# A change to a kernel

A Trainium2 kernel in raw Bass. Each change is traced through the code before it is run; then its result is given, and at the end why.

## The inputs

From the reference program:

~~~python
D_MODEL = 1024
BATCH = 1
SEQ = 256
DEPTH = 2
N_BRANCH = 4
MIX_W = D_MODEL // N_BRANCH
HEAD_DIM = 64
CONV_A_K = 31
NA_HEADS = MIX_W // HEAD_DIM
NA_ROWS = 8
NA_COLS = 16
GRID_W = 64
DIL_HEADS = MIX_W // HEAD_DIM
DIL_PAIRS = ((128, 1), (512, 4), (2048, 16))
SWA_Q_HEADS = MIX_W // HEAD_DIM
SWA_KV_HEADS = SWA_Q_HEADS // 2
SWA_WINDOW = 128
Q_BLOCK = 128
ROPE_THETA = 500000.0
ROPE_DIMS = HEAD_DIM // 4
D_FF = 2816
FFN_CONV_K = 3
EPS = 1e-6
NEG_INF = -1e30
IN_SIZES = (
    N_BRANCH * D_MODEL,
    2 * MIX_W,
    3 * NA_HEADS * HEAD_DIM,
    3 * DIL_HEADS * HEAD_DIM,
    SWA_Q_HEADS * HEAD_DIM,
    2 * SWA_KV_HEADS * HEAD_DIM,
)
N_IN = sum(IN_SIZES)
IN_SPLITS = [int(s) for s in np.cumsum(IN_SIZES)[:-1]]
DEPTH_2 = 1
CHUNK = 128
SSD_INNER = D_MODEL
SSD_HEADDIM = 64
SSD_HEADS = SSD_INNER // SSD_HEADDIM
SSD_GROUPS = 2
SSD_STATE = 128
SSD_CONV = 4
SSD_CONV_DIM = SSD_INNER + 2 * SSD_GROUPS * SSD_STATE
LRU_WIDTH = D_MODEL
LRU_BLOCKS = 4
def setup_inputs(seed=0):
    out = dict(first_inputs(seed))
    for name, value in second_inputs(seed + 1).items():
        if name != "x":
            out[name + "_2"] = value
    return out
def setup_inputs(seed=0):
    import zlib
    import numpy as np
    out = dict(_drawn_inputs(seed))
    spreads = {}
    factors = {'g_mix': 3.23,
     'gate_b': 8.0,
     'a_conv_b': 4.246,
     'a_ln_g': 3.628,
     'a_ln_b': 8.0,
     'na_qn': 8.0,
     'na_kn': 8.0,
     'na_rpb': 3.077,
     'dil_qn': 8.0,
     'dil_kn': 8.0,
     'swa_qn': 8.0,
     'swa_kn': 8.0,
     'swa_sink': 8.0,
     'ffn_conv_b': 4.457,
     'norm_mix_2': 3.556,
     'ssd_conv_b_2': 5.661,
     'ssd_norm_2': 29.068,
     'lru_conv_b_2': 8.386,
     'lru_b_a_2': 35.22,
     'lru_b_i_2': 50.322,
     'norm_ffn_2': 14.743,
     'ffn_conv_b_2': 21.062,
     'norm_final_2': 23.243,
     'ssd_d_2': 64.0}
    for name, (base, spread) in spreads.items():
        noise = np.random.default_rng([zlib.crc32(name.encode()), seed]).standard_normal(out[name].shape)
        drawn = base * np.exp(spread * noise) if base else spread * noise
        out[name] = __import__('jax').numpy.asarray(drawn.astype(out[name].dtype))
    for name, factor in factors.items():
        out[name] = (out[name] * factor).astype(out[name].dtype)
    return out
~~~

## The kernel

This version passes the check below. Parts that the changes do not touch are left out, as marked.

~~~python
from contextlib import ExitStack, contextmanager
import numpy as np
import concourse.bass as bass
from concourse import mybir
F32 = mybir.dt.float32
F32R = mybir.dt.float32r
ALU = mybir.AluOpType
ACT = mybir.ActivationFunctionType
AX = mybir.AxisListType.X
P = 128
T = 256
D = 1024
CH = D // P
DEPTH = 2
EPS = 1e-6
NEG = -1e30
RING = 4
HD = 64
ROPE = 16
NG1 = 4
QKT = 11
VT = 5
TAPS = 31
# ... lines 24 to 26 left out
GROUP_KEYS = ((2, 1), (1, 2), (0, 2))
# ... lines 28 to 36 stand in the diff
PAD1 = -UNITS1 % RING
# ... lines 38 to 46 stand in the diff
    (8, 10, 512, 64, 6), (9, 10, 512, 64, 7)]
def columns(widths):
    at, out = 0, {}
    for name, w in widths:
# ... lines 51 to 57 stand in the diff
RET_H = 4
# ... lines 59 to 76 left out
        self.n, self.loops, self.n_loops, self.last = {}, [], 0, None
    def value(self, sem, role, back=0):
        v = self.n.get((sem.name, role), 0) - back
        for reg, loop in self.loops:
            per = self.per_trip.get((loop, sem.name, role), 0)
            if per:
                v = reg * per + v
        return v
    def skip(self, sem, k=1, role="wait"):
        self.n[(sem.name, role)] = self.n.get((sem.name, role), 0) + k * STEP.get(sem.name, 1)
    def next(self, sem, k=1, role="wait"):
        self.skip(sem, k, role)
        return self.value(sem, role)
    def inc(self, sem, k=1):
        self.skip(sem, k, "made")
        self.last = sem
        return k * STEP.get(sem.name, 1)
    def made(self, sem, back=0):
        return self.value(sem, "made", back)
# ... lines 96 to 99 left out
        before = dict(self.n)
# ... lines 101 to 108 left out
def program(nc, t, per_trip, found, blocks=3):
    with ExitStack() as ctx:
        def sb(name, n, dt=F32):
            return ctx.enter_context(nc.sbuf_tensor(name, [P, n], dt))
        def signal(name, step=1):
            sem = ctx.enter_context(nc.semaphore(name))
            STEP[sem.name] = step
            return sem
        raw = [sb(f"raw{s}", D) for s in range(RING)]
        w_hi = [sb(f"w_hi{s}", D, F32R) for s in range(RING)]
        w_lo = [sb(f"w_lo{s}", D, F32R) for s in range(RING)]
        both = sb("both", 2 * CH * T, F32R)
        h_hi, h_lo = (both, 0), (both, 1)
        y_hi, y_lo = sb("y_hi", 2 * CH * T, F32R), sb("y_lo", 2 * CH * T, F32R)
# ... lines 123 to 125 left out
        common = sb("common", NK0)
# ... lines 127 to 133 left out
        arena = sb("arena", max(NA1, NA2))
# ... lines 135 to 138 left out
        prm = sb("prm", max(NP1, NP2))
        psum = ctx.enter_context(nc.psum_tensor("psum", [P, 8 * 512], F32))
        def a1(name, lo, n):
            return arena[:, A1[name] + lo:A1[name] + lo + n]
        def a2(name, lo, n, parts=P, table=A2):
            lo = lo + table[name]
            return arena[0:parts, lo:lo + n] if isinstance(lo, int) else arena[0:parts, bass.ds(lo, n)]
        def ar(name, lo, n, parts=P):
            return a2(name, lo, n, parts, A2R)
        def c2(name, lo, n, parts=P):
            return a2("consts", K2[name] + lo, n, parts)
        def p2(name, lo=0, n=1, parts=P):
            lo = lo + P2[name]
            return prm[0:parts, lo:lo + n] if isinstance(lo, int) else prm[0:parts, bass.ds(lo, n)]
        def seg(h):
# ... lines 154 to 159 stand in the diff
            heads = 2 * GROUP_TILES[g]
            return a1("gates", 16 * T, 1024).rearrange("p (r h d) -> p r h d", r=2, d=HD)[:, :, 0:heads]
# ... lines 162 to 165 left out
        def gain_rows(at, n=1):
# ... lines 167 to 169 left out
        def bank(b, lo=0, n=512):
            return psum[:, b * 512 + lo:b * 512 + lo + n]
        def tok(buf, half, lo=0, n=D):
            return buf[:, half * D + lo:half * D + lo + n]
        def slot(s):
            return bank(4 + s, 0, T)
        def turned_chunk(c, lo=0, n=T):
# ... lines 177 to 183 left out
        def raw_chunk(c, slots, lo=0, n=T):
# ... lines 185 to 187 left out
        def merged_turned(pair, c, lo=0, n=T):
            return bank(4 + pair[c % 2], c // 2 % 2 * T + lo, n)
        result = arena[:, 2 * CH * T:3 * CH * T]
        ident, ones, ones256 = (common[:, K0[n]:K0[n] + P] for n in ("ident", "ones", "ones256"))
        def part_of(buf, c, lo, n):
            whole, part = buf
            return whole[:, (2 * c + part) * T + lo:(2 * c + part) * T + lo + n]
        def chunk(buf, c, n=1):
            if isinstance(buf, tuple):
                return part_of(buf, c, 0, T)
            return buf[:, c * T:(c + n) * T] if isinstance(c, int) else buf[:, bass.ds(c * T, n * T)]
        raw_full = [signal(f"raw_full{s}", 16) for s in range(RING)]
        hi_ready, lo_ready = signal("hi_ready"), signal("lo_ready")
        unit_done = signal("unit_done")
        slot_free = signal("slot_free")
        act_free = signal("act_free")
# ... lines 204 to 210 stand in the diff
        acc_done = signal("acc_done")
# ... lines 212 to 223 left out
        yhi_ready, ylo_ready = signal("yhi_ready"), signal("ylo_ready")
        mixf_ready = signal("mixf_ready")
        fhi_ready, flo_ready = signal("fhi_ready"), signal("flo_ready")
# ... lines 227 to 229 left out
        conv_done, a_ready, at_ready, m2_ready, root_ready, root_out = (
            signal(n) for n in ("conv_done", "a_ready", "at_ready", "m2_ready", "root_ready", "root_out"))
# ... lines 232 to 245 left out
        branch_out, mt_ready, mhi_ready, mlo_ready = (signal(n) for n in ("branch_out", "mt_ready", "mhi_ready", "mlo_ready"))
        merged_ready, result_dve, result_act = signal("merged_ready"), signal("result_dve"), signal("result_act")
# ... lines 248 to 251 left out
        def _(sp):
# ... lines 253 to 259 left out
            def load_group(at, u, s):
# ... lines 261 to 267 left out
                unit = t["units"][at + first:at + first + step * (n - 1) + 1:step, :, lo:lo + D // n].rearrange("u p c -> p u c")
                sp.dma_start(raw[s][:, :].rearrange("p (u c) -> p u c", u=n), unit).then_inc(raw_full[s], d.inc(raw_full[s]))
            def load(index, s):
                sp.wait_ge(hi_ready, d.next(hi_ready))
                sp.wait_ge(lo_ready, d.next(lo_ready))
                unit = t["units"][index] if isinstance(index, int) else t["units"][bass.ds(index, 1)].rearrange("a p c -> p (a c)")
                sp.dma_start(raw[s][:, :], unit).then_inc(raw_full[s], d.inc(raw_full[s]))
            for s in range(RING):
                load_group(0, RING + s, s)
            sp.dma_start(ck("cos", 0, NK1 - K1["cos"]), t["consts1"][:, K1["cos"]:]).then_inc(consts1_full, d.inc(consts1_full))
            for layer in range(DEPTH):
# ... lines 279 to 293 stand in the diff
                    load(u + layer * PAD1, u % RING)
# ... lines 295 to 300 left out
            def load_columns(first, k, s):
# ... lines 302 to 305 left out
                sp.dma_start(raw[s][:, :].rearrange("p (u c) -> p u c", u=4), unit).then_inc(raw_full[s], d.inc(raw_full[s]))
# ... lines 307 to 337 left out
        def _(act):
            d = Desk(act, "act", per_trip, found)
            units_hi = [0]
            def high(n=1):
                for _ in range(n):
                    if not d.loops and d.n.get((hi_ready.name, "made"), 0) >= total_units:
                        return
                    s = units_hi[0] % RING
                    units_hi[0] += 1
                    act.wait_ge(raw_full[s], d.next(raw_full[s]))
                    act.wait_ge(unit_done, d.next(unit_done, 1, "slot"))
                    act.activation(w_hi[s][:, :], raw[s][:, :], ACT.Copy).then_inc(hi_ready, d.inc(hi_ready))
# ... lines 350 to 426 left out
            def turned_scores(h):
                act.wait_ge(pt_ready, d.next(pt_ready))
                act.activation(a1("pts", h * 512, 512), bank(2), ACT.Copy).then_inc(pts_ready, d.inc(pts_ready))
            def y_high(p):
                act.wait_ge(o_ready, d.next(o_ready))
                act.activation(chunk(y_hi, PIECES[p][4]), bank(3, T, T), ACT.Copy).then_inc(yhi_ready, d.inc(yhi_ready))
            d.skip(unit_done, RING)
            act.dma_start(prm[:, :], t["params1"][0]).then_inc(params_full, d.inc(params_full))
            act.wait_ge(init, d.next(init))
            for layer in range(DEPTH):
                def load_params1():
                    if layer == 0:
                        high()
# ... lines 440 to 450 stand in the diff
                    high()
                    act.wait_ge(unit_done, d.next(unit_done))
                    act.activation(a1("sg", k * T, T), slot(2 + k), ACT.Sigmoid).then_inc(sg_ready, d.inc(sg_ready))
                act.activation(small[:, 57:58], small[:, 60:61], ACT.Sqrt)
                def spread_gains():
                    act.wait_ge(gain_out, d.next(gain_out))
                    if layer == 0:
                        act.wait_ge(consts1_full, 16)
                        act.wait_ge(gain_out, d.next(gain_out))
                        act.activation(ck("hstat", 0, 4 * ROPE), bank(2, 6 * HD, 4 * ROPE), ACT.Copy).then_inc(act_own, d.inc(act_own))
# ... lines 461 to 484 left out
                def turned_tiles(b, j, n):
                    act.wait_ge(qt_ready, d.next(qt_ready))
                    act.activation(a1("qk", j * T, n * T), bank(b, 0, n * T), ACT.Copy).then_inc(qk_ready, d.inc(qk_ready))
                high(4)
                spread_gains()
                for g in range(3):
# ... lines 491 to 493 left out
                    if g:
                        at = GROUP_AT[g - 1]
                        turned_tiles(0, at, 2)
# ... lines 497 to 524 stand in the diff
                        act.activation(a1("sg", 0, 2 * T), a1("conv", 0, 2 * T), ACT.Square).then_inc(sq_ready, d.inc(sq_ready))
                    if p == LN_AT + 2:
                        act.wait_ge(var_ready, d.next(var_ready))
                        act.activation(rows[:, :], bank(3, 0, T), ACT.Copy).then_inc(var_out, d.inc(var_out))
# ... lines 529 to 541 stand in the diff
                    else:
                        for k in range(2):
                            act.wait_ge(hf_ready, d.next(hf_ready))
                            act.activation(a1("sg", k * T, T), a1("conv", k * T, T), ACT.Silu,
                                           bias=prm[:, P1["ln_b"] + k:P1["ln_b"] + k + 1]).then_inc(act_own, d.inc(act_own))
# ... lines 547 to 585 stand in the diff
                    copy_low(k)
                def middle(j, b, k):
                    act.wait_ge(sum_ready, d.next(sum_ready))
                    cols = P1["ffn"] + 4 * k
                    at = (lambda o: prm[:, bass.ds(j * 8 + (cols + o), 1)])
                    act.activation(pre[:, (2 * b + k) * T:(2 * b + k + 1) * T], slot(2 * b + k), ACT.Identity,
                                   scale=at(1), bias=at(3)).then_inc(pre_ready, d.inc(pre_ready))
# ... lines 593 to 640 left out
            def next_slot():
                slots[0] += 1
                return (slots[0] - 1) % RING
# ... lines 644 to 893 left out
        def _(pe):
            d = Desk(pe, "pe", per_trip, found)
            n_units, n_slots = [0], [0]
            def next_slot():
                s = n_slots[0] % RING
                n_slots[0] += 1
                return s
            def mm3(out, hi, lo, r_hi, r_lo, start, stop, **kw):
                pe.matmul(out, hi, r_hi, start=start, stop=False, **kw)
                pe.matmul(out, lo, r_hi, start=False, stop=False, **kw)
                return pe.matmul(out, hi, r_lo, start=False, stop=stop, **kw)
            def blocks_of(w, k):
                return w[:, k * P:(k + 1) * P]
            def unit():
                s = n_units[0] % RING
                n_units[0] += 1
                pe.wait_ge(lo_ready, d.next(lo_ready))
                return s
            def linear_unit(src_hi, src_lo, first=None, free=slot_free):
                s = unit()
                o = slot(next_slot())
                if free is not None:
                    pe.wait_ge(free, d.next(free))
                for c in range(CH):
                    if first is not None:
                        pe.wait_ge(first, d.next(first))
                    last = mm3(o, blocks_of(w_hi[s], c), blocks_of(w_lo[s], c), chunk(src_hi, c), chunk(src_lo, c),
                               c == 0, c == CH - 1)
                last.then_inc(unit_done, d.inc(unit_done))
# ... lines 923 to 994 left out
                        at = A1["qk"] + TILE_AT[q_tile] * T + r * P
                        ak = A1["qk"] + TILE_AT[k_tile] * T
# ... lines 997 to 1019 left out
            def last_two_turning(hi, lo, c, ready):
                pair = []
                spare[:] = [(n_slots[0] + 2) % RING, (n_slots[0] + 3) % RING]
                def piece(half, g, k):
                    at, cols = (c + k) * T + half * P, slice(g * 512, (g + 1) * 512)
                    return mm3(bank(2 * half + g), hi[:, at:at + P], lo[:, at:at + P], w_hi[pair[k]][:, cols], w_lo[pair[k]][:, cols],
                               False, k == 1, skip_group_check=True)
                for half, g in ((0, 0), (0, 1), (1, 0)):
                    for k in range(2):
                        if half == g == 0:
                            pair.append(unit())
                            pe.wait_ge(ready, d.next(ready))
                        last = piece(half, g, k)
                    last.then_inc(acc_done, d.inc(acc_done))
                pe.wait_ge(slot_free, d.value(slot_free, "wait", -RING))
                pe.wait_ge(x_ready, d.next(x_ready, 2))
                turn_raw(0, range(CH))
                piece(1, 1, 0).then_inc(unit_done, d.inc(unit_done))
                pe.wait_ge(x_ready, d.next(x_ready))
                turn_raw(1, range(4)).then_inc(turned, d.inc(turned))
                piece(1, 1, 1).then_inc(unit_done, d.inc(unit_done))
# ... lines 1041 to 1084 left out
            for layer in range(DEPTH):
# ... lines 1086 to 1089 left out
                def group_unit(g, part):
                    s = unit()
                    if part == 0:
                        free = slot_free if g < 2 else act_free
                        pe.wait_ge(free, d.next(free, 2))
                        next_slot(), next_slot()
                    for half in range(2):
                        for c in range(2):
                            at = 2 * part + c, half * P, P
# ... lines 1099 to 1103 left out
                def turn_tiles(g, tiles, b):
                    for k, j in enumerate(tiles):
# ... lines 1106 to 1113 stand in the diff
                last.then_inc(gain_out, d.inc(gain_out))
# ... lines 1115 to 1130 left out
                pe.wait_ge(act_free, d.value(act_free, "wait", -1))
# ... lines 1132 to 1135 left out
                for p in range(len(PIECES)):
                    more = p + 1 < len(PIECES)
                    fill()
                    if p == 0:
# ... lines 1140 to 1145 stand in the diff
                        scores(p + 1)
                    fill()
                    if p:
                        pe.wait_ge(yhi_ready, d.next(yhi_ready))
                        pe.wait_ge(ylo_ready, d.next(ylo_ready))
# ... lines 1151 to 1155 left out
                        pe.wait_ge(var_out, d.next(var_out))
# ... lines 1157 to 1164 stand in the diff
                    if p == LN_AT:
                        for k in range(2):
                            last = pe.matmul(bank(3, 0, T), ones256, a1("conv", k * T, T), start=(k == 0), stop=(k == 1))
                        last.then_inc(mean_ready, d.inc(mean_ready))
                    if p == LN_AT + 1:
                        pe.wait_ge(sq_ready, d.next(sq_ready))
                        for k in range(2):
# ... lines 1172 to 1211 stand in the diff
            linear_unit(h_hi, h_lo, hlo_ready)
# ... lines 1213 to 1432 left out
        def _(dve):
# ... lines 1434 to 1522 left out
                        dve.tensor_scalar(bank(3, k * T, T), u, prm[:, w:w + 1], prm[:, P1["conv_b"] + k:P1["conv_b"] + k + 1], ALU.mult, ALU.add)\
# ... lines 1524 to 1561 left out
                dve.tensor_tensor(a1("sc", (2 * (p % 2) + h) * 512, 512).rearrange("p (r k) -> p r k", r=2), bank(h).rearrange("p (r k) -> p r k", r=2),
                                  small[:, c + 4:c + 6].to_broadcast([P, 2, T]), ALU.mult).then_inc(sc_ready, d.inc(sc_ready))
# ... lines 1564 to 1583 left out
            for layer in range(DEPTH):
                norm(P1["g_mix"], new_params=True)
                for k in range(2):
                    dve.wait_ge(sg_ready, d.next(sg_ready))
                    lo = k * (T + TAPS - 1) + TAPS // 2
# ... lines 1589 to 1595 stand in the diff
                        i = next(taps, None)
# ... lines 1597 to 1605 left out
                def rope(g):
# ... lines 1607 to 1622 left out
                    for half in range(2):
                        dve.wait_ge(vec, d.made(vec, 1))
                        dve.tensor_tensor(whole[half], whole[half], other[half], ALU.add).then_inc(vec, d.inc(vec))
                def keys(g):
                    first, n_keys = GROUP_KEYS[g][0], 2 * GROUP_KEYS[g][1]
                    dve.wait_ge(vec, d.made(vec))
                    for half in range(2):
                        part = group_bank(g, half)[:, first * P:first * P + n_keys * HD].rearrange("p (h d) -> p h d", d=HD)
# ... lines 1631 to 1636 stand in the diff
                dve.wait_ge(gain_ready, d.next(gain_ready))
# ... lines 1638 to 1651 left out
                for p in range(len(PIECES)):
                    if p + 1 < len(PIECES):
                        softmax_scores(p + 1)
                    else:
                        dve.wait_ge(sd_ready, d.next(sd_ready))
                        dve.reciprocal(rstd[:, :], rows[:, :]).then_inc(vec, d.inc(vec))
                        dve.wait_ge(d.last, d.made(d.last))
# ... lines 1659 to 1664 stand in the diff
                        dve.wait_ge(yhi_ready, d.next(yhi_ready))
                        dve.tensor_tensor(chunk(y_lo, 0, 2), a1("sg", 0, 2 * T), chunk(y_hi, 0, 2).bitcast(F32), ALU.subtract)\
                            .then_inc(ylo_ready, d.inc(ylo_ready))
# ... lines 1668 to 1670 left out
                    if p == LN_AT:
                        dve.wait_ge(mean_ready, d.next(mean_ready))
# ... lines 1673 to 1705 stand in the diff
                    buf = [pre[:, (2 * b + k) * T:(2 * b + k + 1) * T] for k in range(2)]
                    up = 2 * b + 1
                    here = bank(3, 0, T) if first else low_part(up)[0]
# ... lines 1709 to 1712 left out
                    def last_tap(k, dst, done):
                        dve.scalar_tensor_tensor(dst[:, 0:T - 1], slot(2 * b + k)[:, 1:T], at(k, 2), buf[k][:, 0:T - 1], ALU.mult, ALU.add)\
                            .then_inc(done, d.inc(done))
# ... lines 1716 to 1754 left out
            def next_slot():
                slots[0] += 1
                return (slots[0] - 1) % RING
# ... lines 1758 to 1850 left out
                dve.tensor_copy(a2("qk", b * T, T), slot(s)).then_inc(slot_free, d.inc(slot_free))
# ... lines 1852 to 1859 left out
                dve.tensor_copy(a2("qk", (RING + q) * T, T), slot(s)).then_inc(slot_free, d.inc(slot_free))
# ... lines 1861 to 1943 left out
                dve.tensor_tensor(a2("qk", c * T, T), a2("qk", c * T, T), c2("cos", 0, T), ALU.mult)\
# ... lines 1945 to 1948 left out
                dve.tensor_tensor(a2("qk", c * T, T), a2("qk", c * T, T), tmp, ALU.add)\
# ... lines 1950 to 2052 left out
    common = np.zeros((P, NK0), np.float32)
# ... lines 2054 to 2056 left out
    k1 = np.zeros((P, NK1), np.float32)
    part = np.arange(P)
# ... lines 2059 to 2081 left out
def cols(w, order):
    w = w[:, order]
    return w.reshape(CH, P, -1, P).transpose(2, 1, 0, 3).reshape(-1, P, D)
# ... lines 2085 to 2090 stand in the diff
    return v.reshape(-1, P).T
def interleave(*parts):
    return np.stack(parts, 1).reshape(-1, *parts[0].shape[1:])
def lag2(pairs, acc):
    out = []
    for j in range(len(pairs)):
        out += list(pairs[j])
        if j >= 2:
            out.append(acc[j - 2])
    return out + [acc[-2], acc[-1]]
def block1_layout(a):
    units, params, bias = [], [], []
# ... lines 2103 to 2108 left out
    swa_heads = np.concatenate([np.arange(64) + 64 * h for h in (0, 2, 1, 3)])
# ... lines 2110 to 2125 stand in the diff
        units.append(np.zeros((PAD1, P, D), np.float32))
        p = np.zeros((P, NP1), np.float32)
        def put(name, m):
# ... lines 2129 to 2135 stand in the diff
        put("ln_g", per_part(a["a_ln_g"][l]))
        put("ln_b", per_part(a["a_ln_b"][l]))
        gains = ["na_qn"] * 2 + ["na_kn"] * 2 + ["dil_qn"] * 2 + ["dil_kn"] * 2 + ["swa_qn"] * 2 + ["swa_kn"]
        put("qk_g", np.stack([np.tile(a[g][l], 2) for g in gains], 1))
# ... lines 2140 to 2148 left out
def constants2():
    k = np.zeros((P, NK2), np.float32)
    part, q = np.arange(P), np.arange(T)
    k[part ^ 1, K2["perm"] + part] = 1.0
    inv = np.float32(1.0) / (np.float32(10000.0) ** np.linspace(0.0, 1.0, 64, dtype=np.float32))
    ang = q.astype(np.float32)[None, :] * inv[part // 2][:, None]
    k[:, K2["cos"]:K2["cos"] + T] = np.cos(ang)
    k[:, K2["sin"]:K2["sin"] + T] = np.sin(ang) * np.where(part % 2, 1, -1)[:, None]
    back = np.concatenate([q[None, :] - part[:, None], (q[None, P:] - part[:, None] - P)], 1)
    k[:, K2["causal"]:K2["causal"] + W15] = back >= 0
    for h in range(RET_H):
        log_gamma = np.log(1.0 - 2.0 ** (-5.0 - h))
        k[:, K2["decay"] + h * W15:K2["decay"] + (h + 1) * W15] = np.where(back >= 0, np.exp(np.maximum(back, 0) * log_gamma), 0) * P ** -0.5
        k[:, K2["hot"] + h * RET_H + h] = 1.0 / (2 * P)
    for h in range(HEADS):
        k[h, K2["sel"] + h * P:K2["sel"] + (h + 1) * P] = 1.0
    return k
# ... lines 2166 to 2168 left out
    z, xbc, dt, ly, lx, qk, v, g, gates = (cols(w, np.arange(lo, hi)) for lo, hi in (
        (o[0], o[1]), (o[1], o[2]), (o[2], o[2] + P), (o[3], o[4]), (o[4], o[5]), (o[5], o[7]), (o[7], o[8]), (o[8], o[9]), (o[9], o[10])))
# ... lines 2171 to 2173 left out
    wb = [cols(m, np.arange(D)) for m in a["w_branch_2"][0]]
    gb = [interleave(gates[n * CH:(n + 1) * CH], wb[n]) for n in range(3)]
    wo = rows_of(a["w_o_2"][0])
# ... lines 2177 to 2179 left out
    units = [lx, dt, xbc, interleave(lru, qk[:4]), qk[4:], ly, gb[1], v, z, g, gb[0], gb[2], wo, ff]
    p = np.zeros((P, NP2), np.float32)
    def put(name, m):
        p[:m.shape[0], P2[name]:P2[name] + m.shape[1]] = m
# ... lines 2184 to 2199 left out
def kernel(**inputs):
# ... lines 2201 to 2203 left out
    units, params1, bias1 = block1_layout(a)
    units2, params2 = block2_layout(a)
# ... lines 2206 to 2212 stand in the diff
             for n, v in arrays.items()}
        t["out"] = nc.dram_tensor("out", (D, T), F32, kind="ExternalOutput").ap()
# ... lines 2215 to 2221 left out
~~~

## The check

Each version is built for the chip and then run in the instruction-level simulator with its race detector on. The run must end, and the outputs must be finite and agree with the reference within bounds. A version can fail by a data race, a semaphore race, a deadlock, NaN or inf, wrong values, a read of memory that it has not written, or a refusal by the build. The simulator fills memory that was never written with NaN and refuses most reads of bytes that still belong to an earlier tile.

## Change 1, to the kernel above

~~~diff
--- before.py
+++ after.py
@@ -28,9 +28,7 @@
 GROUP_ROPE = ((1, 2), (3, 1), (0, 4))
 GROUP_AT = (0, 3, 7)
 TILE_AT = {0: 0, 5: 1, 10: 2, 1: 3, 2: 4, 3: 5, 4: 6, 6: 7, 7: 8, 8: 9, 9: 10}
-LAG = 3
 LN_AT = 2
-LATE_GATES = 2
 SCALE = 0.125
 UNITS1 = 4 + QKT + VT + 4 * CH + 2 * CH + 3 * FF1
 UNITS_BEFORE = 4 + QKT + VT
@@ -38,9 +36,8 @@
 REAL = DEPTH * UNITS1
 SWA_TILE = 8
 SPARE1, SPARE2 = (2, 3), (3, 0)
-BRANCH_AT = (0, 1, 2, 4, 6, 8, 10, 12)
-OUT_AT = (3, 5, 7, 9, 11, 13, 14, 15)
-BRANCH_ORDER = [*BRANCH_AT[:LAG + 1]] + [k for c in range(CH - LAG - 1) for k in (OUT_AT[c], BRANCH_AT[c + LAG + 1])] + [*OUT_AT[CH - LAG - 1:]]
+MIX_ORDER = [(n, g) for g in range(2) for n in (1, 2, 0, 3)]
+GATES_SUMMED = ((0,), (1,), (2, 3), (4,), (5,), (6, 7))
 PIECES = [
     (0, 2, 0, 64, 2), (1, 3, 128, 64, 3),
     (4, 6, 256, 64, 4), (5, 7, 384, 64, 5),
@@ -51,7 +48,7 @@
         out[name] = at
         at += w
     return out, at
-P1, NP1 = columns([("g_mix", CH), ("g_ffn", CH), ("gate_b", 4 * CH), ("conv_w", 2 * TAPS), ("conv_b", 2),
+P1, NP1 = columns([("g_mix", CH), ("g_ffn", CH), ("conv_w", 2 * TAPS), ("conv_b", 2),
                    ("ln_g", 2), ("ln_b", 2), ("qk_g", QKT), ("sink", 4), ("ffn", 8 * FF1)])
 SSD_T = 12
 HEADS, GROUPS = 16, 2
@@ -154,6 +151,13 @@
             return a2("seg", h % 4 * W15, W15) if h % 4 < 3 else pre[:, 0:W15]
         def ck(name, lo, n, parts=P):
             return arena[0:parts, A1["consts"] + K1[name] + lo:A1["consts"] + K1[name] + lo + n]
+        def gate_home(k, half):
+            n, g = MIX_ORDER[k]
+            return a1("gates", half * 4 * D + n * D + g * 512, 512)
+        def mixed_tokens(half, lo, n):
+            return a1("qk", half * D + lo, n)
+        def mixed_turned(g, pair, k, lo=0, n=T):
+            return bank(4 + pair[k % 2] if g else 2 + k % 2, k // 2 * T + lo, n)
         def group_bank(g, half):
             return bank(4 + 2 * (g % 2) + half)
         def group_squares(g):
@@ -204,7 +208,8 @@
         x_in = [signal(f"x_in{q}", 16) for q in range(4)]
         loaded, consts1_full = signal("loaded", 16), signal("consts1_full", 16)
         params_full = signal("params_full", 16)
-        bias_full = signal("bias_full", 16)
+        bias_full, gate_b_full = signal("bias_full", 16), signal("gate_b_full", 16)
+        gate_sum, tanh_ready = signal("gate_sum"), signal("tanh_ready")
         init = signal("init")
         vec, act_own = signal("vec"), signal("act_own")
         gate_done = signal("gate_done")
@@ -279,15 +284,13 @@
                 at = layer * (UNITS1 + PAD1)
                 mixed = UNITS_BEFORE + 4 * CH
                 done = 0 if layer else 2 * RING
-                branches = [mixed + k for k in BRANCH_ORDER]
-                order = list(range(mixed - 2)) + branches[:2] + [mixed - 2, branches[2], mixed - 1] + branches[3:]
-                for u in range(done, len(order)):
+                for u in range(done, mixed + 2 * CH):
                     s = (layer * UNITS1 + u) % RING
                     if RING <= u < UNITS_BEFORE:
                         load_group(at, u, s)
                     else:
-                        load(at + order[u], s)
-                first, end = layer * UNITS1 + len(order), (layer + 1) * UNITS1
+                        load(at + u, s)
+                first, end = layer * UNITS1 + mixed + 2 * CH, (layer + 1) * UNITS1
                 ahead = -first % RING
                 groups = (end - first - ahead) // RING
                 for u in range(first, first + ahead):
@@ -440,11 +443,11 @@
                     else:
                         act.dma_start(prm[:, :], t["params1"][layer]).then_inc(params_full, d.inc(params_full))
                 norm(load_params1, P1["g_mix"], 2, True, 0 if layer else 1)
-                act.activation(prm[:, P1["gate_b"]:P1["gate_b"] + 4 * CH], prm[:, P1["gate_b"]:P1["gate_b"] + 4 * CH], ACT.Copy, scale=0.5)\
-                    .then_inc(act_own, d.inc(act_own))
-                act.wait_ge(d.last, d.made(d.last))
                 act.dma_start(a1("bias", 0, 4 * 2 * T), t["bias1"][layer])\
                     .then_inc(bias_full, d.inc(bias_full))
+                def load_gate_bias(n):
+                    act.dma_start(a1("gates", n * D, D), t["gate_b1"][layer:layer + 1, n * D:(n + 1) * D].broadcast_to([P, D]))\
+                        .then_inc(gate_b_full, d.inc(gate_b_full))
                 high()
                 d.skip(unit_done, 2)
                 for k in range(2):
@@ -497,28 +500,27 @@
                         turned_tiles(1, at + 2, GROUP_TILES[g - 1] - 2)
                     high()
                     queries(g)
+                    load_gate_bias(g)
                     high()
                 act.activation(small[:, 62:63], small[:, 60:61], ACT.Exp)
                 act.wait_ge(unit_done, d.next(unit_done, 4))
                 for half in range(2):
                     last = act.activation(a1("v", half * VT * P, 4 * P), group_bank(3, half), ACT.Copy)
                 last.then_inc(act_free, d.inc(act_free, 2))
+                load_gate_bias(3)
                 high()
                 exps(0, 0)
                 turned_tiles(2, GROUP_AT[2], 2)
-                gate_tiles = [0]
-                def gate():
-                    g = gate_tiles[0]
-                    gate_tiles[0] += 1
-                    late = g - 4 * CH + LATE_GATES
-                    act.wait_ge(unit_done, d.next(unit_done))
-                    act.activation(a1("gates", g * T, T), slot((UNITS_BEFORE + g) % RING) if late < 0 else bank(late, 0, T), ACT.Tanh, scale=0.5,
-                                   bias=prm[:, P1["gate_b"] + g:P1["gate_b"] + g + 1]).then_inc(act_free, d.inc(act_free))
-                gate()
+                def gates(k):
+                    for half in (1, 0):
+                        act.wait_ge(gate_sum, d.next(gate_sum))
+                        last = act.activation(gate_home(k, half), gate_home(k, half), ACT.Tanh, scale=0.5)
+                    last.then_inc(tanh_ready, d.inc(tanh_ready))
                 exps(0, 1)
                 turned_tiles(2, GROUP_AT[2] + 2, 2)
                 for p in range(len(PIECES)):
                     more = p + 1 < len(PIECES)
+                    summed_before = GATES_SUMMED[p - 1] if p else ()
                     high()
                     if p == LN_AT + 1:
                         act.wait_ge(hf_ready, d.next(hf_ready))
@@ -529,13 +531,14 @@
                     if not more:
                         act.activation(rows[:, :], rows[:, :], ACT.Sqrt, bias=small[:, 60:61]).then_inc(sd_ready, d.inc(sd_ready))
                         act.activation(small[:, 61:62], small[:, 60:61], ACT.Silu)
-                    gate()
+                    for k in summed_before[:1]:
+                        gates(k)
                     high()
                     turned_scores(0)
-                    gate()
-                    high()
+                    high(1 if more else 2)
                     turned_scores(1)
-                    gate()
+                    for k in summed_before[1:]:
+                        gates(k)
                     high()
                     if more:
                         exps(p + 1, 0)
@@ -547,39 +550,32 @@
                         act.wait_ge(d.last, d.made(d.last))
                         act.activation(chunk(y_hi, 0, 2), a1("sg", 0, 2 * T), ACT.Copy).then_inc(yhi_ready, d.inc(yhi_ready))
                     y_high(p)
-                    gate()
                     high()
                     if more:
                         exps(p + 1, 1)
-                        gate()
                 def feed_high(b, *homes):
                     n = T // len(homes)
                     for k, home in enumerate(homes):
                         act.wait_ge(mixf_ready, d.next(mixf_ready))
                         act.activation(f_hi[:, b * T + k * n:b * T + (k + 1) * n], home[:, k * n:(k + 1) * n], ACT.Copy)\
                             .then_inc(fhi_ready, d.inc(fhi_ready))
-                def mixed_high(c):
-                    act.wait_ge(mixf_ready, d.next(mixf_ready))
-                    act.activation(chunk(y_hi, CH + c), bank(7 - 2 * (c % 2), 0, T), ACT.Copy, scale=0.5)\
-                        .then_inc(fhi_ready, d.inc(fhi_ready))
-                mixed_high(0)
+                def mixed_highs(g, pair):
+                    act.wait_ge(mt_ready, d.next(mt_ready))
+                    for k in range(4):
+                        if k >= 2:
+                            act.wait_ge(mlo_ready, d.next(mlo_ready))
+                        act.activation(chunk(y_hi, CH + 4 * g + k), mixed_turned(g, pair, k), ACT.Copy, scale=0.5)\
+                            .then_inc(mhi_ready, d.inc(mhi_ready))
+                    d.skip(mlo_ready, 2)
+                gates(6)
                 high()
-                d.skip(unit_done, 2)
-                gate()
-                high()
-                mixed_high(1)
-                high()
-                mixed_high(2)
-                d.skip(unit_done)
-                gate()
-                high(2)
-                mixed_high(3)
-                high()
-                for c in range(4, CH):
-                    high(2)
-                    mixed_high(c)
-                high(2)
-                d.skip(unit_done, 2 * CH - 3)
+                gates(7)
+                high(4)
+                mixed_highs(0, None)
+                high(7)
+                mixed_highs(1, (0, 1))
+                high(3)
+                d.skip(unit_done, 4 * CH + 2 * CH)
                 late_norm(P1["g_ffn"], SPARE1, (0, 1))
                 def taken_low(k):
                     act.wait_ge(unit_done, d.next(unit_done))
@@ -1106,8 +1102,22 @@
                         for half in range(2):
                             last = pe.transpose(bank(b, k * T + half * P, P), group_tokens(g, half, j * P, P), ident)
                     last.then_inc(qt_ready, d.inc(qt_ready))
+                parts = iter(range(4 * len(MIX_ORDER)))
+                pair = []
                 def fill():
-                    linear_unit(h_hi, h_lo, free=act_free)
+                    k, part = divmod(next(parts), 4)
+                    s = unit()
+                    if part == 0:
+                        free = act_free if k < 2 else slot_free
+                        pe.wait_ge(free, d.next(free, 2))
+                        pair[:] = [next_slot(), next_slot()]
+                    for half in range(2):
+                        for c in range(2):
+                            at = 2 * part + c, half * P, P
+                            last = mm3(bank(4 + pair[half]), part_of(h_hi, *at), part_of(h_lo, *at),
+                                       w_hi[s][:, c * 512:(c + 1) * 512], w_lo[s][:, c * 512:(c + 1) * 512],
+                                       part == 0 and c == 0, part == 3 and c == 1)
+                    last.then_inc(unit_done, d.inc(unit_done))
                 for k in range(6):
                     last = pe.matmul(bank(2, k * HD, HD), prm[:, P1["qk_g"] + 2 * k:P1["qk_g"] + 2 * k + 1].to_broadcast([P, P]), ident[:, 0:HD],
                                      start=True, stop=True)
@@ -1140,6 +1150,8 @@
                         pe.wait_ge(qk_ready, d.next(qk_ready))
                     turn_scores(p, 0)
                     fill()
+                    if not more:
+                        fill()
                     pe.wait_ge(pts_ready, d.next(pts_ready))
                     turn_scores(p, 1)
                     if more:
@@ -1157,8 +1169,7 @@
                     pe.wait_ge(pts_ready, d.next(pts_ready))
                     attend(p)
                     fill()
-                    if more:
-                        fill()
+                    fill()
                     if p in (LN_AT, LN_AT + 1):
                         pe.wait_ge(yhi_ready, d.value(yhi_ready, "wait", -1))
                         pe.wait_ge(ylo_ready, d.value(ylo_ready, "wait", -1))
@@ -1172,40 +1183,46 @@
                             last = pe.matmul(bank(3, 0, T), ones256, a1("sg", k * T, T), start=(k == 0), stop=(k == 1))
                         last.then_inc(var_ready, d.inc(var_ready))
                 d.skip(hf_ready, 2)
-                pe.wait_ge(yhi_ready, d.next(yhi_ready, 2))
-                pe.wait_ge(ylo_ready, d.next(ylo_ready, 2))
-                def branch_unit(free):
+                def branch_unit(n):
                     s = unit()
-                    pe.wait_ge(free, d.next(free, 2))
-                    pair = [next_slot(), next_slot()]
-                    for n in range(NG1):
-                        o = bank(4 + pair[n // 2], n % 2 * T, T)
-                        for c in (2 * n, 2 * n + 1):
-                            last = mm3(o, blocks_of(w_hi[s], c), blocks_of(w_lo[s], c), chunk(y_hi, c), chunk(y_lo, c),
-                                       c == 2 * n, c == 2 * n + 1)
+                    pe.wait_ge(slot_free, d.next(slot_free, 2))
+                    pair = next_slot(), next_slot()
+                    for half in range(2):
+                        for c in range(2):
+                            at = (2 * n + c) * T + half * P
+                            last = mm3(bank(4 + pair[half]), y_hi[:, at:at + P], y_lo[:, at:at + P],
+                                       w_hi[s][:, c * 512:(c + 1) * 512], w_lo[s][:, c * 512:(c + 1) * 512], c == 0, c == 1)
                     last.then_inc(unit_done, d.inc(unit_done))
                 def out_unit(c):
                     s = unit()
-                    pe.wait_ge(flo_ready, d.next(flo_ready))
+                    pe.wait_ge(mlo_ready, d.next(mlo_ready, 4) if c == 0 else d.value(mlo_ready, "wait") if c < 4 else d.next(mlo_ready))
                     token_rows(s, y_hi, y_lo, CH + c, 0, first=(c == 0))
                     token_rows(s, y_hi, y_lo, CH + c, 1, first=(c == 0)).then_inc(unit_done, d.inc(unit_done))
-                def late_gate(b):
-                    s = unit()
-                    for c in range(CH):
-                        last = mm3(bank(b, 0, T), blocks_of(w_hi[s], c), blocks_of(w_lo[s], c), chunk(h_hi, c), chunk(h_lo, c), c == 0, c == CH - 1)
-                    last.then_inc(unit_done, d.inc(unit_done))
-                for c in range(LAG + 1):
-                    branch_unit(act_free if c < 2 else slot_free)
-                    if c in (1, 2):
-                        late_gate(c - 1)
-                pe.wait_ge(act_free, d.next(act_free, LATE_GATES))
-                for c in range(LAG + 1, CH):
-                    out_unit(c - LAG - 1)
-                    branch_unit(slot_free)
-                for c in range(CH - LAG - 1, CH - 2):
+                def turn_mixed(g):
+                    pe.wait_ge(merged_ready, d.next(merged_ready))
+                    pair = None
+                    if g:
+                        pe.wait_ge(slot_free, d.next(slot_free, 2))
+                        pair = next_slot(), next_slot()
+                    for k in range(4):
+                        for half in range(2):
+                            last = pe.transpose(mixed_turned(g, pair, k, half * P, P), mixed_tokens(half, g * 512 + k * P, P), ident)
+                    last.then_inc(mt_ready, d.inc(mt_ready))
+                for k in range(4):
+                    if MIX_ORDER[k][0] in (0, 3):
+                        pe.wait_ge(yhi_ready, d.next(yhi_ready))
+                        pe.wait_ge(ylo_ready, d.next(ylo_ready))
+                    branch_unit(MIX_ORDER[k][0])
+                branch_unit(MIX_ORDER[4][0])
+                turn_mixed(0)
+                for k in range(5, 8):
+                    branch_unit(MIX_ORDER[k][0])
+                    out_unit(k - 5)
+                turn_mixed(1)
+                for c in range(3, CH - 2):
                     out_unit(c)
                 next_slot(), next_slot()
-                last_two_turning(y_hi, y_lo, 2 * CH - 2, flo_ready)
+                last_two_turning(y_hi, y_lo, 2 * CH - 2, mlo_ready)
                 feed_forward(FF1 - 2)
                 last_two(f_hi, f_lo, 0, flo_ready)
             turn_norm()
@@ -1589,7 +1606,7 @@
                     dve.tensor_tensor(a1("u", lo, T), slot(k), a1("sg", k * T, T), ALU.mult)\
                         .then_inc(slot_free if k else vec, d.inc(slot_free if k else vec, RING if k else 1))
                 dve.wait_ge(slot_free, d.made(slot_free))
-                d.skip(unit_done, RING + QKT + VT + 4 * CH - LATE_GATES)
+                d.skip(unit_done, RING + QKT + VT)
                 taps = iter(range(TAPS))
                 def conv_taps(n):
                     for _ in range(n):
@@ -1631,6 +1648,15 @@
                         out = group_tokens(g, half, first * P, n_keys * HD).rearrange("p (h d) -> p h d", d=HD)
                         last = dve.tensor_tensor(out, part, head_factors(rstd, g)[:, half, 2 * first:2 * first + n_keys].to_broadcast([P, n_keys, HD]), ALU.mult)
                     last.then_inc(kn_ready, d.inc(kn_ready))
+                def gate_sums(k):
+                    dve.wait_ge(unit_done, d.next(unit_done, 4))
+                    if k == 0:
+                        dve.wait_ge(gate_b_full, d.next(gate_b_full, 4))
+                    for half in (1, 0):
+                        dve.tensor_tensor(gate_home(k, half), bank(4 + 2 * (k % 2) + half), gate_home(k, 0), ALU.add)\
+                            .then_inc(gate_sum, d.inc(gate_sum))
+                    dve.wait_ge(gate_sum, d.made(gate_sum))
+                    dve.sem_inc(slot_free, d.inc(slot_free, 2))
                 conv_taps(10)
                 dve.wait_ge(consts1_full, 16)
                 dve.wait_ge(bias_full, d.next(bias_full))
@@ -1659,6 +1685,7 @@
                         for k in range(2):
                             dve.scalar_tensor_tensor(a1("conv", k * T, T), a1("conv", k * T, T), prm[:, P1["ln_g"] + k:P1["ln_g"] + k + 1], rstd[:, :], ALU.mult, ALU.mult)\
                                 .then_inc(hf_ready, d.inc(hf_ready))
+                        gate_sums(GATES_SUMMED[p][0])
                     if p + 1 < len(PIECES):
                         weights(p + 1, 0)
                     else:
@@ -1673,33 +1700,43 @@
                         for k in range(2):
                             dve.tensor_tensor(a1("conv", k * T, T), a1("conv", k * T, T), bank(3, 0, T), ALU.subtract)\
                                 .then_inc(hf_ready if k else vec, d.inc(hf_ready if k else vec))
-                dve.wait_ge(act_free, d.next(act_free, 8 + 4 * CH - LATE_GATES))
-                def mix(c):
-                    b = c % 2
-                    one, two = bank(6 - 2 * b), bank(7 - 2 * b)
-                    gat = a1("gates", c * 4 * T, 4 * T)
-                    part = a1("sc", b * 512, 512)
+                    for k in GATES_SUMMED[p] if p + 1 < len(PIECES) else GATES_SUMMED[p][1:]:
+                        gate_sums(k)
+                def mix(k):
+                    n, g = MIX_ORDER[k]
+                    first = k % 4 == 0
+                    pair = [2 * (k % 2), 2 * (k % 2) + 1]
                     dve.wait_ge(unit_done, d.next(unit_done))
-                    dve.scalar_tensor_tensor(part, gat[:, 0:512], 1.0, one, ALU.add, ALU.mult).then_inc(vec, d.inc(vec))
-                    dve.scalar_tensor_tensor(two, gat[:, 512:1024], 1.0, two, ALU.add, ALU.mult).then_inc(vec, d.inc(vec))
-                    dve.wait_ge(d.last, d.made(d.last))
-                    dve.tensor_tensor(part[:, T:2 * T], two[:, T:2 * T], part[:, T:2 * T], ALU.add).then_inc(vec, d.inc(vec))
-                    dve.tensor_tensor(two[:, 0:T], two[:, 0:T], part[:, 0:T], ALU.add).then_inc(vec, d.inc(vec))
-                    dve.wait_ge(d.last, d.made(d.last))
-                    dve.tensor_tensor(two[:, 0:T], two[:, 0:T], part[:, T:2 * T], ALU.add).then_inc(mixf_ready, d.inc(mixf_ready))
-                    dve.wait_ge(fhi_ready, d.next(fhi_ready))
-                    dve.scalar_tensor_tensor(chunk(y_lo, CH + c), two[:, 0:T], 0.5, chunk(y_hi, CH + c).bitcast(F32), ALU.mult, ALU.subtract)\
-                        .then_inc(flo_ready, d.inc(flo_ready))
+                    dve.wait_ge(tanh_ready, d.next(tanh_ready))
+                    for half in range(2):
+                        here = bank(4 + pair[half])
+                        out = mixed_tokens(half, g * 512, 512) if first else here
+                        dve.scalar_tensor_tensor(out, gate_home(k, half), 1.0, here, ALU.add, ALU.mult).then_inc(vec, d.inc(vec))
+                    if not first:
+                        for half in range(2):
+                            dve.wait_ge(vec, d.made(vec, 1))
+                            part = mixed_tokens(half, g * 512, 512)
+                            done = merged_ready if half and k % 4 == 3 else vec
+                            dve.tensor_tensor(part, part, bank(4 + pair[half]), ALU.add).then_inc(done, d.inc(done))
                     dve.wait_ge(d.last, d.made(d.last))
                     dve.sem_inc(slot_free, d.inc(slot_free, 2))
-                for c in range(CH):
-                    if c == CH - 1:
-                        dve.wait_ge(act_free, d.next(act_free, LATE_GATES))
-                    mix(c)
-                    if c in (1, 2) or LAG <= c < CH - 1:
-                        d.skip(unit_done, 1)
-                d.skip(unit_done, LAG - 1)
-                d.skip(unit_done, 1)
+                def mixed_lows(g, pair):
+                    for k in range(4):
+                        dve.wait_ge(mhi_ready, d.next(mhi_ready))
+                        dve.scalar_tensor_tensor(chunk(y_lo, CH + 4 * g + k), mixed_turned(g, pair, k), 0.5, chunk(y_hi, CH + 4 * g + k).bitcast(F32), ALU.mult, ALU.subtract)\
+                            .then_inc(mlo_ready, d.inc(mlo_ready))
+                    if g:
+                        dve.wait_ge(mlo_ready, d.made(mlo_ready))
+                        dve.sem_inc(slot_free, d.inc(slot_free, 2))
+                for k in range(len(MIX_ORDER)):
+                    mix(k)
+                    if k == 4:
+                        mixed_lows(0, None)
+                    if k in (5, 6):
+                        d.skip(unit_done)
+                mixed_lows(1, (0, 1))
+                d.skip(unit_done, CH - 3)
+                d.skip(act_free, 8)
                 late_norm(P1["g_ffn"], SPARE1)
                 def ffn(j, b, first=False, last=False):
                     at = (lambda k, o: prm[:, bass.ds(j * 8 + (P1["ffn"] + 4 * k + o), 1)])
@@ -2085,6 +2122,9 @@
 def cols_by_two(w, order):
     w = w[:, order]
     return w.reshape(2, CH // 2, P, -1, 2 * P).transpose(3, 0, 2, 1, 4).reshape(-1, P, D)
+def cols_by_four(w, order):
+    w = w[:, order]
+    return w.reshape(4, 2, P, -1, 4 * P).transpose(3, 0, 2, 1, 4).reshape(-1, P, D)
 def rows_of(w):
     return w.reshape(-1, P, D)
 def per_part(v):
@@ -2110,16 +2150,16 @@
     for l in range(DEPTH):
         w = a["w_in"][l]
         o = np.cumsum([0, 4096, 512, 768, 768, 256, 256])
-        gate_order = np.arange(4096).reshape(4, CH, P).transpose(1, 0, 2).ravel()
+        gate_order = np.concatenate([n * D + g * 512 + np.arange(512) for n, g in MIX_ORDER])
         na, dil, sq, kv = o[2], o[3], o[4], o[5]
         qk = np.concatenate([na + np.arange(512), dil + np.arange(512), sq + swa_heads, kv + np.arange(128)])
         v = np.concatenate([na + 512 + np.arange(256), dil + 512 + np.arange(256), kv + 128 + np.arange(128)])
-        units += [cols(w, o[1] + np.arange(512)), cols(w, qk), cols_by_two(w, v[:-P]), cols(w, v[-P:]), cols(w, gate_order)]
+        units += [cols(w, o[1] + np.arange(512)), cols(w, qk), cols_by_two(w, v[:-P]), cols(w, v[-P:]), cols_by_four(w, gate_order)]
         wb = a["w_branch"][l].copy().reshape(4, 256, D)
         wb[3] = wb[3][swa_heads]
-        wb = wb.reshape(4 * 2, P, CH, P).transpose(2, 1, 0, 3).reshape(CH, P, D)
+        wb = [wb[n, :, g * 512:(g + 1) * 512].reshape(2, P, 512).transpose(1, 0, 2).reshape(P, D) for n, g in MIX_ORDER]
         wo = rows_of(a["w_out"][l])
-        units.append(np.stack(lag2([(u,) for u in wb], wo)))
+        units.append(np.stack([*wb[:5], wb[5], wo[0], wb[6], wo[1], wb[7], *wo[2:]]))
         up = cols(a["w_up"][l], np.arange(2 * 2816))
         down = rows_of(a["w_down"][l])
         units.append(np.stack(lag2([(up[j], up[FF1 + j]) for j in range(FF1)], down)))
@@ -2129,7 +2169,6 @@
             p[:, P1[name]:P1[name] + m.shape[1]] = m
         put("g_mix", per_part(a["g_mix"][l]))
         put("g_ffn", per_part(a["g_ffn"][l]))
-        put("gate_b", per_part(a["gate_b"][l].reshape(-1)[gate_order]))
         cw = a["a_conv_w"][l]
         put("conv_w", np.concatenate([cw[:, :P].T, cw[:, P:].T], 1))
         put("conv_b", per_part(a["a_conv_b"][l]))
@@ -2206,7 +2245,7 @@
     units += units2
     common, k1 = constants()
     arrays = {"x": np.ascontiguousarray(a["x"][0].T), "units": np.ascontiguousarray(np.concatenate(units)),
-              "params1": params1, "bias1": np.ascontiguousarray(bias1), "common": common, "consts1": k1, "params2": params2, "consts2": constants2()}
+              "params1": params1, "gate_b1": np.ascontiguousarray(a["gate_b"].reshape(DEPTH, -1)), "bias1": np.ascontiguousarray(bias1), "common": common, "consts1": k1, "params2": params2, "consts2": constants2()}
     def build(per_trip, found):
         nc = bacc.Bacc("TRN2", target_bir_lowering=False, num_devices=1)
         t = {n: nc.dram_tensor(f"in_{n}", v.shape, mybir.dt.from_np(v.dtype), kind="ExternalInput").ap()
~~~

### Trace

1. The diff in order.
   - Constants: `LAG`, `LATE_GATES`, `BRANCH_AT`, `OUT_AT` and `BRANCH_ORDER` go; `MIX_ORDER` and `GATES_SUMMED` come.
   - `prm` loses `gate_b`.
   - New helpers: `gate_home` (gates), `mixed_tokens` (qk), `mixed_turned` (banks 2,3 or 4,5).
   - New semaphores: `gate_b_full`, `gate_sum`, `tanh_ready`.
   - SP loads units in straight order.
   - ACT: the prm copy and its wait go, four bias DMAs come, tanh runs in place, `high` calls are re-spaced, `mixed_highs` replaces `mixed_high`.
   - PE: `fill` produces token-major gates; `branch_unit`, `out_unit` and `turn_mixed` are new or rewritten.
   - DVE: `gate_sums`, `mix` and `mixed_lows`, with new skips.
   - Host: `cols_by_four`, `wb`, the unit order, `gate_b1`.

2. Does the layout agree with the matmuls? `cols_by_four` gives, per block of 512 columns, four units of two 128-row chunks. `fill` reads chunk `2 * part + c` against weight columns `c * 512`, which matches. `gate_order` is `n * D + g * 512`, the same block as `gate_home`. Each `wb` is `[128, 2*512]`, and `branch_unit` uses tokens at `(2 * n + c) * T + half * P`. Each output is 512 fp32, one bank. The units after the gates run b0..b4, b5, o0, b6, o1, b7, o2..o7, which is PE's sequence. Values agree.

3. Are there 32 fills? The old ACT `gate()` calls before the tail were 1 + 5*5 + 4 = 30, matching 4*CH-2. The new last piece has two more fills, so 32, and `iter(range(32))` is exactly used up. The leading fill lies in left-out lines, but the old balance fixes it at one.

4. `high()` calls from the loop on: old 30 + 1+1+1+2+1+8+2 = 46; new 25+6 + 1+4+7+3 = 46. The pacing matters too. Counted with the left-out `high` calls, 24 units precede the loop, so 70 are converted by `late_norm`, two beyond the 68. In the last piece ACT converts 49, 50, then 51 and 52 after `turned_scores(0)`. PE issues `turn_scores(p, 0)` before fills 48 and 49, so ACT is not held by them. Unit 50's slot needs unit 46 done, which is the first fill of that piece. After it, `high(4)` reaches 59 and needs b3 (55), whose slots come from `mix(1)`. `high(7)` reaches 66 and needs o2 (62). `turn_mixed(1)` follows unit 62. No cycle.

5. Fill slots. Groups 2 and 3 plus gate blocks 0 and 1 consume `act_free` 2+2+4 = 8, and ACT makes 8; DVE skips 8. Slots before block 0 number 4+8 = 12, so block 0 takes banks 4,5 and DVE's `4 + 2 * (k % 2)` agrees. Block 2 waits for `gate_sums(0)`: it starts at fill 8 in piece 1, and that sum sits at the end of DVE's piece 0 and needs fills 0..3. Block 4 starts at fill 16, the first of piece 3; sums 2 and 3 end piece 2 and need fills 11 and 15, both issued. Block 7 starts at fill 28 in piece 5 and needs sum 5 from piece 4. Sum 6 inside the last piece needs fill 27, ahead of the `turn_scores`. Closed.

6. Does in-place bias use survive? `for half in (1, 0)` reads `gate_home(k, 0)` into half 1 first, then overwrites half 0. The bias wait is for all four DMAs of the layer, so sharing one semaphore is safe; the Trainium skill's DMA page says only the full count means landed. Tanh waits for one `gate_sum` per half, in that order. `mix` waits for `tanh_ready` on the later half; ScalarE's queue is strict FIFO by the skill's PSUM page.

7. Are the gates bytes free early? The bias goes to columns 0..4095. The squares are at `16 * T`, columns 4096..5119, in half 1. The first half-1 sum lands at 5120 after piece 0. Where the group tokens live is left out; no printed line puts them below 4096.

8. Mix slots. b0 and b1 wait for sums 6 and 7, b2..b7 for mix 0..5, `turn_mixed(1)` for mix 6 on banks 4,5, which b6 used. `last_two_turning` waits four further: mix 7 and `mixed_lows(1)` supply 2+2. The slot count is again 0 mod 4, giving spare (2,3) = `SPARE1`.

9. Banks 2,3 during `turn_mixed(0)`: previous readers were `turned_scores` and the y copies. `pts_ready` and the last `yhi_ready`/`ylo_ready` waits at k=2 and 3 precede it. The sixth increment is chunks 0,1 (n=0), the seventh is chunk 7 (n=3). `out_unit(0)` then waits for four `mlo_ready`, each after its `mhi_ready`, so neither reader remains. Between ACT and DVE, chunks 0 and 2 share a bank; ACT waits for one low before chunk 2 and two before chunk 3. No collision.

10. Counts. `mlo_ready` on PE: 4, then out 4, out 5 and the last two make 8. ACT: 2 waits and 2 skipped per group. DVE `unit_done`: 20+32+8+2+5 = 67, old 20+30+8+6+2+1 = 67. ACT: 48 skipped against 32 gate waits + 16. `mixf`, `fhi` and `flo` lose 8 on makers and waiters alike. `mt_ready`, `mhi_ready`, `mlo_ready` and `merged_ready` may be used by block 2; its waits are left out, so whether another engine waits there with an unadvanced count cannot be settled.

11. `mixed_tokens` overwrites qk. `mix(0)` waits for b0's `unit_done`, after all score matmuls in PE order. Within `mix`, `d.made(vec, 1)` covers each half's product. Group 1 columns are disjoint from those being transposed.

12. Operands are legal: DVE takes one PSUM tensor, fp32 output. The bias DMA broadcasts a source, which may repeat; `broadcast_to` is a spelling not printed elsewhere. The removed ACT wait guarded the prm scaling, which is gone with its reader.

13. All traced counts, slots and orders close. The riskiest new access is the transposition into banks 2,3: the `pts_ready`, `yhi_ready` and `ylo_ready` waits precede it, and the `mlo_ready` wait of 4 before `out_unit(0)` keeps its readers clear. Residual risk lies in hidden block 2 waits and the gates tenants. The forecast is a pass.

Verdict before the run: it passes the check (chance of passing: 80 in 100).

### Result

The version passed the check.

## Why change 1 passed

A near version failed with a data race:

~~~text
RaceCondition: Single-core race (core 0)
WRITE(arena) without proper synchronization with prior op WRITE(arena) which is DVE instruction #1147, but this WRITE is only synchronized with DVE instructions through #1144.
Prior Instruction I-13149 : DVE TensorScalarPtr wait:S[act_free]>=4 out=[dt.float32@arena_set+4096:[[22496, 128], [1, 512]]] in=[dt.float32@arena_set+4096:[[22496, 128], [1, 512]], 1, dt.float32@arena_set:[[22496, 128], [1, 512]]] op0=AluOpType.add reverse0=False op1=AluOpType.mult reverse1=False apply_transpose=False is_tensor_scalar_addr=False is_scalar_tensor_tensor=True is_tensor_tensor_scan=False negate_second_output=False  update:S[conv_done]++1
[cut]
~~~

From that version to this one:

~~~diff
--- before.py
+++ after.py
@@ -1737,4 +1737,5 @@
                 mixed_lows(1, (0, 1))
                 d.skip(unit_done, CH - 3)
+                d.skip(act_free, 8)
                 late_norm(P1["g_ffn"], SPARE1)
                 def ffn(j, b, first=False, last=False):
~~~

The change removes the two DVE waits that kept its `act_free` ledger level: `d.next(act_free, 8 + 4 * CH - LATE_GATES)`, which is 38, and `d.next(act_free, LATE_GATES)`, which is 2. ACT's 32 gate increments go as well. The printed balance leaves 8 per layer: PE takes 4 for groups 2 and 3 and 4 for gate blocks 0 and 1. DVE no longer waits on them, so `d.skip(act_free, 8)` advances its count. `Desk.next` derives every later threshold from that count.

The near version lacks only this line. Its message shows a DVE instruction that updates `conv_done` and carries `wait:S[act_free]>=4`. Four is a threshold counted from zero; after two layers of 8 it would be 20. ACT's 16 earlier increments already satisfy 4, so the wait orders nothing in the current phase. The detector then finds an arena write ordered after DVE only through #1144, while #1147 also wrote there.

The message does not print the second writer. Likely the premature wait broke the ordering that these arena writes relied on; those block 2 lines are left out. The deciding rule comes from the code: a count from which an engine takes a later threshold must advance by every increment made before it that must not meet that wait, waited for or not. That the threshold becomes 20 in the passing version is derived, not printed.

On a chip. No chip run of this version is shown, and a pass in the simulator leaves that open.

The trace in hindsight. The forecast was right. Step 5 decided it, with "ACT makes 8; DVE skips 8", though it never said what the skip protects, and step 13 named banks 2,3 as the riskiest place instead.

Step 4 is false: "before fills 48 and 49". Fill 0 is unit 20, so after `turn_scores(p, 0)` PE issues units 47 and 48, fills 27 and 28. Step 5 is false: fill 27 "ahead of the `turn_scores`". It follows `turn_scores(p, 0)` and precedes `turn_scores(p, 1)`. Neither changes the outcome.

Steps 3, 5, 7 and 10 rested partly on left-out lines. The pass settles in simulation the doubts about block 2's counts and the tenants of the gates region.

To carry over. When a change removes waits on a semaphore whose thresholds come from a running count, check that the waiting engine still advances its count by the increments that remain, since a later wait may otherwise be met by old ones.
